# A change to a kernel

A Trainium2 kernel in Tile for eight cores. Each change is traced through the code before it is run; then its result is given, and at the end why.

## The inputs

From the reference program:

~~~python
D_MODEL = 1024
BATCH = 1
SEQ = 512
DEPTH = 1
GRID_W = 64
HEAD_DIM = 64
ATTN_HEADS = 8
ATTN_KV_HEADS = 2
ATTN_GROUP = ATTN_HEADS // ATTN_KV_HEADS
ROPE_THETA = 10000.0
Q_BLOCK = 128
HGRN_HEADS = 8
HGRN_KEY_DIM = 64
HGRN_VAL_DIM = 64
HGRN_CHUNK = 32
ATTN_WIDTH = ATTN_HEADS * HEAD_DIM
KV_WIDTH = ATTN_KV_HEADS * HEAD_DIM
HGRN_KW = HGRN_HEADS * HGRN_KEY_DIM
HGRN_VW = HGRN_HEADS * HGRN_VAL_DIM
D_FF = 2816
NORM_EPS = 1e-6
IN_SPLITS = (ATTN_WIDTH, KV_WIDTH, KV_WIDTH, HGRN_KW, HGRN_KW, HGRN_KW, HGRN_VW, HGRN_VW, D_MODEL, D_MODEL)
IN_WIDTH = 3 * KV_WIDTH + ATTN_WIDTH - KV_WIDTH + 3 * HGRN_KW + 2 * HGRN_VW + 2 * D_MODEL
kernel_name = "hybrid_gqa_axial_hgrn2_macaron"
_drawn_inputs = setup_float32
def setup_float32(seed: int = 0) -> dict:
    key = jax.random.key(0)
    ks = jax.random.split(key, 20)
    f32 = jnp.float32
    def w(k, shape, fan_in):
        return jax.random.normal(k, shape, f32) * (fan_in ** -0.5)
    def gain(k, shape):
        return 1.0 + 0.02 * jax.random.normal(k, shape, f32)
    return {
        "x": jax.random.normal(ks[0], (BATCH, SEQ, D_MODEL), f32),
        "ffn1_norm_g": gain(ks[1], (DEPTH, D_MODEL)),
        "ffn1_w_gate": w(ks[2], (DEPTH, D_MODEL, D_FF), D_MODEL),
        "ffn1_w_up": w(ks[3], (DEPTH, D_MODEL, D_FF), D_MODEL),
        "ffn1_w_down": w(ks[4], (DEPTH, D_FF, D_MODEL), D_FF),
        "mix_norm_g": gain(ks[5], (DEPTH, D_MODEL)),
        "w_in": w(ks[6], (DEPTH, D_MODEL, IN_WIDTH), D_MODEL),
        "q_norm_g": gain(ks[7], (DEPTH, HEAD_DIM)),
        "k_norm_g": gain(ks[8], (DEPTH, HEAD_DIM)),
        "hgrn_lb_logits": 0.1 * jax.random.normal(ks[9], (2, DEPTH + 1, HGRN_KW), f32),
        "hgrn_out_norm_g": gain(ks[10], (DEPTH, HGRN_VW)),
        "w_branch_attn": w(ks[11], (DEPTH, ATTN_WIDTH, D_MODEL), ATTN_WIDTH),
        "w_branch_hgrn": w(ks[12], (DEPTH, HGRN_VW, D_MODEL), HGRN_VW),
        "w_out": w(ks[13], (DEPTH, D_MODEL, D_MODEL), D_MODEL),
        "ffn2_norm_g": gain(ks[14], (DEPTH, D_MODEL)),
        "ffn2_w_gate": w(ks[15], (DEPTH, D_MODEL, D_FF), D_MODEL),
        "ffn2_w_up": w(ks[16], (DEPTH, D_MODEL, D_FF), D_MODEL),
        "ffn2_w_down": w(ks[17], (DEPTH, D_FF, D_MODEL), D_FF),
        "final_norm_g": gain(ks[18], (D_MODEL,)),
    }
def setup_float32(seed=0):
    import zlib
    import numpy as np
    out = dict(_drawn_inputs(seed))
    spreads = {}
    factors = {'ffn1_norm_g': 5.869,
     'mix_norm_g': 5.759,
     'q_norm_g': 8.0,
     'k_norm_g': 8.0,
     'hgrn_lb_logits': 8.0,
     'hgrn_out_norm_g': 8.0,
     'ffn2_norm_g': 7.548,
     'final_norm_g': 2.91}
    for name, (base, spread) in spreads.items():
        noise = np.random.default_rng([zlib.crc32(name.encode()), seed]).standard_normal(out[name].shape)
        drawn = base * np.exp(spread * noise) if base else spread * noise
        out[name] = __import__('jax').numpy.asarray(drawn.astype(out[name].dtype))
    for name, factor in factors.items():
        out[name] = (out[name] * factor).astype(out[name].dtype)
    return out
def setup_inputs():
    return {k: jnp.asarray(v).astype(jnp.bfloat16) for k, v in setup_float32(0).items()}
~~~

## The kernel

This version passes the check below. Parts that the changes do not touch are left out, as marked.

~~~python
import numpy as np
import ml_dtypes
import concourse.bass as bass
from concourse import mybir
from concourse.libnrt import PhysicalAddress, logical_to_physical_core_id, get_dma_mask_from_physical
BF = mybir.dt.bfloat16
F16 = mybir.dt.float16
F32 = mybir.dt.float32
AF = mybir.ActivationFunctionType
OP = mybir.AluOpType
AX = mybir.AxisListType
EPS = 1e-6
def input_shard_spec():
    w4 = ("core_b", "hbm")
    return {
        "x": (None, "core_a", None),
        "ffn1_w_gate": (None, None, w4), "ffn1_w_up": (None, None, w4), "ffn1_w_down": (None, w4, None),
        "ffn2_w_gate": (None, None, w4), "ffn2_w_up": (None, None, w4), "ffn2_w_down": (None, w4, None),
        "w_branch_attn": (None, None, "hbm"), "w_branch_hgrn": (None, None, "hbm"),
        "w_out": (None, "hbm", None),
        "hgrn_lb_logits": (None, None, "hbm"), "hgrn_out_norm_g": (None, "hbm"),
    }
def peer(arm, lg):
    base = arm.logical - arm.logical % 8
    ph = logical_to_physical_core_id(base + lg, arm.node_id_4)
    pa = PhysicalAddress.from_phys(ph, arm.node_id_4)
    return pa, get_dma_mask_from_physical(arm.pa.phys, ph)
def count(arm, lg):
    base = arm.logical - arm.logical % 8
    ph = logical_to_physical_core_id(base + lg, arm.node_id_4)
    return bin(get_dma_mask_from_physical(ph, arm.pa.phys)).count("1")
# ... lines 32 to 49 left out
def rope_consts():
    pos = np.arange(512, dtype=np.float32)
    inv = (np.float32(10000.0) ** (-np.arange(16, dtype=np.float32) / 16)).astype(np.float32)
    ang = np.concatenate([np.floor(pos / 64)[:, None] * inv, (pos % 64)[:, None] * inv], axis=1)
    return np.concatenate([np.cos(ang), np.sin(ang)], axis=1).astype(np.float32)
def kernel(tc, ins, outs):
    nc = tc.nc
    V, A, T, G, SP = nc.vector, nc.scalar, nc.tensor, nc.gpsimd, nc.sync
# ... lines 58 to 63 left out
    d_pair = nc.inline_tensor((np.tile(eye[:32, :32], (4, 4))).astype(np.float32), name="c_pair")
    d_rope = nc.inline_tensor(rope_consts(), name="c_rope")
    SYNC = mybir.DependencyInfo(mybir.DependencyClass.Sync, mybir.DependencyReason.DATA)
    with tc.sbuf_pool(name="w", bufs=1) as wp, tc.psum_pool(name="ps", bufs=5) as pp:
        def sb(shape, dt, name, tag=None):
            return wp.tile(shape, dt, name=name, tag=tag or name)
        def bank(name, dt=F32, hold=False):
            return pp.tile([128, 512] if dt == F32 else [128, 1024], dt, name=name, tag="hold" if hold else "bank", bufs=3 if hold else 5)
        gates = {}
        def load(out, in_, gate=None):
            d = SP.dma_start(out=out, in_=in_)
            if gate is not None:
                gates.setdefault(gate, []).append(d)
            return d
        def mark(gate, inst):
            for d in gates.pop(gate, ()):
                tc.add_manual_dep(d.ins, inst.ins.name, SYNC, reason="load window " + gate)
# ... lines 81 to 83 left out
        d1 = sb([128, 6, 1024], BF, "d1", tag="w2")
        ident = sb([128, 128], BF, "ident")
# ... lines 86 to 94 left out
        A.dma_start(out=ident[:], in_=d_id[:, :])
# ... lines 96 to 109 left out
        def wslice(o, w):
            for t_, o_, w_ in wsec.values():
                if o_ <= o < o_ + w_:
                    return t_[:, :, o - o_:o - o_ + w]
        wv = ins["w_in"][0].rearrange("(k p) n -> p k n", p=128)
        def load_in(dst, off, width, gate=None, part=None):
            lo, n = part or (0, width)
            load(wslice(dst, width)[:, :, lo:lo + n], wv[:, :, bass.ds(hh * width + off + lo, n)], gate)
# ... lines 118 to 137 left out
        hng = sb([128, 256], BF, "hng")
# ... lines 139 to 146 left out
        for t_, nm in ((wba, "w_branch_attn"), (wbh, "w_branch_hgrn")):
            load(t_[:, 0:2, :], ins[nm][0][bass.ds(hh * 256, 256), :].rearrange("(k p) n -> p k n", p=128), "g3")
            load(t_[:, 2:4, :], ins[nm][0][bass.ds((1 - hh) * 256, 256), :].rearrange("(k p) n -> p k n", p=128), "g3")
        wo = sb([128, 4, 1024], BF, "wo")
        wov = ins["w_out"][0].rearrange("(k p) n -> p k n", p=128)
        for k in range(0, 4, 2):
            load(wo[:, k:k + 2], wov[:, k:k + 2], "g3")
        g2v = ins["ffn2_w_gate"][0].rearrange("(k p) n -> p k n", p=128)
        u2v = ins["ffn2_w_up"][0].rearrange("(k p) n -> p k n", p=128)
        gu2 = sb([128, 2, 8, 704], BF, "gu2", tag="w0")
        for c in range(2):
            for i, v_ in enumerate((g2v, u2v)):
                load(gu2[:, i, :, 352 * c:352 * c + 352], v_[:, :, 352 * c:352 * c + 352], ("g3", "g4", "g5", "g6")[2 * c + i])
        d2 = sb([128, 6, 1024], BF, "d2", tag="w2")
        dd2 = ins["ffn2_w_down"][0]
        load(d2[:, 0:5, 0:512], dd2[0:640, 0:512].rearrange("(k p) n -> p k n", p=128), "g7")
        load(d2[0:64, 5, :], dd2[640:704, :], "g7")
        load(d2[:, 0:5, 512:1024], dd2[0:640, 512:1024].rearrange("(k p) n -> p k n", p=128), "g7")
        fng = sb([128, 256], BF, "fng")
        pairm = sb([128, 128], F32, "pairm")
        for c in range(4):
            load(fng[32 * c:32 * c + 32, :], ins["final_norm_g"][256 * c:256 * c + 256].partition_broadcast(32), "g7")
        load(pairm[:], d_pair[:, :], "g7")
        ra1 = [sb([128, 512], BF, f"ra1{n}") for n in range(2)]
        rb1 = [sb([128, 512], BF, f"rb1{n}") for n in range(2)]
# ... lines 172 to 175 left out
        r2 = [sb([128, 512], BF, f"r2{n}") for n in range(2)]
# ... lines 177 to 182 left out
        ones = sb([128, 128], F32, "ones")
        wu = sb([128, 512], BF, "wu")
        V.memset(wu[:], 0.0)
        G.memset(nhalf[:], -0.5)
        rc2 = sb([128, 3], F32, "rc2")
        re2 = sb([128, 3], F32, "re2")
        for i_, f_ in enumerate((1.0, 4.0)):
            G.memset(rc2[:, i_:i_ + 1], f_ / 1024)
            G.memset(re2[:, i_:i_ + 1], f_ * EPS)
        G.memset(ones[:], 1.0)
        G.memset(rs[:, :, :, :, 0:64], 0.0)
        G.memset(rs[:, :, :, :, 64:66], 1.0)
        G.memset(outb[0][:], 0.0)
        G.memset(outb[1][:], 0.0)
        def rstd_of(ss, n, scale, name, eng=None):
            o = sb([128, n], F32, name)
            (eng or G).tensor_scalar(out=o[:], in0=ss, scalar1=scale, scalar2=EPS, op0=OP.mult, op1=OP.add)
            G.tensor_tensor(out=o[:], in0=o[:], in1=nhalf[:, 0:n], op=OP.pow)
            return o
        with tc.collective(replica_groups=[list(range(8))],
                           shared_outs=[ra1[0][:], ra1[1][:], rb1[0][:], rb1[1][:], kv[:], rs[:], oa[:], oh[:], r2[0][:], r2[1][:], hxo[:], ryo[:], x2r[:], r3[0][:], r3[1][:], outb[0][:], outb[1][:]], sems=22) as cc, \
                tc.manual_schedule(engines={mybir.EngineType.PE, mybir.EngineType.Activation, mybir.EngineType.DVE, mybir.EngineType.Pool}):
            sem = cc.sems
            POOL = [mybir.EngineType.Pool]
            LAG, NLOC = 3, 5
# ... lines 208 to 210 left out
            def switch(lag=LAG):
                idx = len(sent)
                sent.append({})
                lo, done[0] = done[0], max(done[0], idx - lag + 1)
                for arm in tc.SwitchCoreId(POOL, n=128):
                    key = (arm.logical, arm.pa.phys)
                    for i_ in range(lo, idx - lag + 1):
                        drain(arm, key, i_)
                    yield (arm, idx, key)
            def drain(arm, key, i):
                if i >= 0 and sent[i].get(key):
                    n_, srcs = sent[i][key]
                    cc.wait_inc(local[i % NLOC], n_, acquire_for_writing=srcs, block_collective=True)
            def send(ctx, lg, dst, src, s):
                arm, idx, key = ctx
                pa, mask = peer(arm, lg)
                cc.remote_dma(dst, src, remote_sem=s, pid=pa.pnc, routing_id=pa.rid, dma_engine_mask=mask, local_sem=local[idx % NLOC])
                n_, srcs = sent[idx].get(key, (0, []))
                sent[idx][key] = (n_ + bin(mask).count("1"), srcs + [src])
            def warm(n, name, hold=True):
                b_ = bank(name, hold=hold)
                for _ in range(n):
                    T.matmul(b_[:], lhsT=wu[:, 0:128], rhs=wu[:], start=True, stop=True)
            blk = (V.partition_id() // 2) % 2
            warm(9, "wua")
            gp = bank("gp", BF)
            gains = sb([128, 24], F32, "gains")
            T.transpose(gp[:, 0:24], gain_r[:, :], ident[0:24, 0:24])
            A.activation(gains[:], gp[:, 0:24], AF.Copy)
            junk = sb([128, 1024], BF, "junk")
            junk2 = sb([128, 1024], BF, "junk2", tag="j2")
# ... lines 242 to 244 left out
            for j in range(2):
                for k in range(8):
                    o_ = 256 * (k % 4) + 128 * j
                    T.transpose(px[k // 4][:, o_:o_ + 128], xin[:, j, 128 * k:128 * k + 128], ident[:])
            for q_ in range(2):
                V.tensor_tensor(out=xT[:, 2 * q_:2 * q_ + 2].rearrange("p k j t -> p k (j t)"), in0=px[0][:, 512 * q_:512 * q_ + 512].rearrange("p (k t) -> p k t", k=2),
                                in1=gains[:, 2 * q_:2 * q_ + 2].unsqueeze(2).to_broadcast([128, 2, 256]), op=OP.mult)
            for k in range(4):
                A.activation(xT[:, 4 + k].rearrange("p j t -> p (j t)"), px[1][:, 256 * k:256 * k + 256], AF.Copy, scale=gains[:, 4 + k:5 + k])
            warm(3, "wub")
            A.activation(junk[:], xin[:, 0, :], AF.Square, accum_out=ss1[:, 0:1])
            V.scalar_tensor_tensor(out=junk2[:], in0=xin[:, 1, :], scalar=1.0, in1=xin[:, 1, :], op0=OP.mult, op1=OP.mult, accum_out=ss1[:, 1:2])
            rs1 = rstd_of(ss1[:], 2, 1.0 / 1024, "rs1")
            dg = sb([128, 2, 128], F32, "dg")
            for j in range(2):
                V.tensor_scalar(out=dg[:, j, :], in0=ident[:], scalar1=rs1[:, j:j + 1], scalar2=None, op0=OP.mult)
            R = sb([128, 256], F32, "R")
            hT = sb([128, 6, 256], BF, "hT", tag="b3")
            sg = sb([128, 6, 256], BF, "sg", tag="a3")
            gs = sb([128, 6, 256], F32, "gs", tag="g6")
            for c in range(3):
                blks = [(2 * c, 128), (2 * c + 1, 128 if c < 2 else 64)]
                bg = bank(f"bg{c}")
                bu = bank(f"bu{c}")
                parts = [(128, 2 * c, 2)] if c < 2 else [(128, 4, 1), (64, 5, 1)]
                vw = lambda b_, mw, m, nb_: b_[0:mw, 256 * (m - 2 * c):256 * (m - 2 * c) + 256 * nb_].rearrange("p (a t) -> p a t", a=nb_)
                rbc = lambda mw, nb_: R[0:mw, :].unsqueeze(1).to_broadcast([mw, nb_, 256])
                for w_, b_ in ((0, bg), (1, bu)):
                    for i, (m, mw) in enumerate(blks):
                        for k in range(8):
                            o_ = 128 * m
                            T.matmul(b_[0:mw, 256 * i:256 * i + 256], lhsT=gu1[:, w_, k, o_:o_ + mw], rhs=xT[:, k].rearrange("p j t -> p (j t)"),
                                     start=(k == 0), stop=(k == 7))
                    if c == 0 and w_ == 1:
# ... lines 279 to 300 left out
            p1 = sb([128, 2, 1024], BF, "p1", tag="a4")
            for j in range(2):
                for n in range(2):
                    c_ = slice(512 * n, 512 * n + 512)
                    bd = bank(f"bd{j}{n}", hold=True)
                    for m in range(6):
                        mw = 128 if m < 5 else 64
                        mm = T.matmul(bd[:], lhsT=hT[0:mw, m, 128 * j:128 * j + 128], rhs=d1[0:mw, m, 512 * n:512 * n + 512],
                                      start=(m == 0), stop=(j == 0 and m == 5))
                        if j == 1 and n == 0 and m == 0:
                            mark("g0", mm)
                    if j == 1:
                        T.matmul(bd[:], lhsT=ident[:], rhs=ra1[n][:], start=False, stop=True)
                    sc_ = 1.0 if j == 0 else 0.5
                    A.activation(p1[:, j, c_], bd[:], AF.Copy, scale=sc_)
                    for ctx in switch():
                        arm = ctx[0]
                        lg = arm.logical % 8
                        if j == 0:
                            send(ctx, lg ^ 2, ra1[n][:], p1[:, 0, c_], sem[0 if n == 0 else 13 + 6])
                            cc.wait_inc(sem[0 if n == 0 else 13 + 6], count(arm, lg ^ 2), acquire=[ra1[n][:]])
                        else:
                            send(ctx, lg ^ 1, rb1[n][:], p1[:, 1, c_], sem[1 if n == 0 else 12])
                            cc.wait_inc(sem[1 if n == 0 else 12], count(arm, lg ^ 1), acquire=[rb1[n][:]])
                if j == 0:
                    A.activation(lbt[:], lbd[:].rearrange("p a b -> p (a b)"), AF.Tanh, scale=0.5)
                    V.tensor_scalar(out=lbt[:], in0=lbt[:], scalar1=-0.25, scalar2=-0.25, op0=OP.mult, op1=OP.add)
            def col(s_, o, w):
                return s_[o // 512][:, o % 512:o % 512 + w] if isinstance(s_, list) else s_[:, o:o + w]
            def sum_exchange(srcs, gcol, name, gate=None, gate_at=0, halves=True):
                hx = sb([128, 8, 128], BF, name)
                bs = [bank(name + "a"), bank(name + "b")]
                bx = [bank(name + "c", hold=True), bank(name + "d", hold=True)]
                last = len(srcs) - 1
                for i, s_ in enumerate(srcs):
                    for q_ in range(2):
                        for k in range(4 * q_, 4 * q_ + 4):
                            mm = T.matmul(bs[q_][:, 128 * (k % 4):128 * (k % 4) + 128], lhsT=col(s_, 128 * k, 128), rhs=ident[:],
                                          start=(i == 0 and k % 4 == 0), stop=(i == last), skip_group_check=True)
                            if gate and i == gate_at and k == 0:
                                mark(gate, mm)
                        if i == last and q_ == 0 and halves:
                            T.matmul(bx[0][:], lhsT=ident[:], rhs=col(s_, 0, 512), start=False, stop=True, skip_group_check=True)
                    for q_ in range(2):
                        if not (i == last and q_ == 0 and halves):
                            T.matmul(bx[q_][:], lhsT=ident[:], rhs=col(s_, 512 * q_, 512), start=(i == 0), stop=(i == last), skip_group_check=True)
                for q_ in range(2):
                    V.tensor_tensor(out=hx[:, 4 * q_:4 * q_ + 4, :], in0=bs[q_][:].rearrange("p (k t) -> p k t", k=4),
                                    in1=gains[:, gcol + 4 * q_:gcol + 4 * q_ + 4].unsqueeze(2).to_broadcast([128, 4, 128]), op=OP.mult)
                ss = sb([128, 2], F32, name + "ss")
                for q_ in range(2):
                    A.activation(junk[:, 512 * q_:512 * q_ + 512], bx[q_][:], AF.Square, accum_out=ss[:, q_:q_ + 1])
                rr_ = sb([128, 2], F32, name + "r")
                V.scalar_tensor_tensor(out=rr_[:], in0=ss[:, 0:1].to_broadcast([128, 2]), scalar=ss[:, 1:2], in1=rc2[:, 0:2], op0=OP.add, op1=OP.mult)
                V.tensor_tensor(out=rr_[:], in0=rr_[:], in1=re2[:, 0:2], op=OP.add)
                G.tensor_tensor(out=rr_[:], in0=rr_[:], in1=nhalf[:, 0:2], op=OP.pow)
                xb = sb([128, 1024], BF, name + "x", tag="j2" if name == "hx2" else name + "x")
                return hx, rr_, xb, bx
            hx1, rx2, x1, bx1 = sum_exchange([xin[:, 1, :], p1[:, 1, :], rb1], 8, "hx1", "g1", 1)
            rx, rxh = rx2[:, 0:1], rx2[:, 1:2]
            def proj(o, w, b_, lo=0):
                for k in range(8):
                    mm = T.matmul(b_[:, lo:lo + w], lhsT=hx1[:, k, :], rhs=wslice(o, w)[:, k, :], start=(k == 0), stop=(k == 7))
                return mm
# ... lines 365 to 398 left out
            def rope(E_, lo, n, tb):
                a_ = akq[:, lo:lo + n, :]
                if tb == 0:
                    E_.tensor_tensor(out=ra[:, lo:lo + n, :], in0=a_, in1=ropeA[:, tb, :].unsqueeze(1).to_broadcast([128, n, 64]), op=OP.mult)
                for half in range(2):
                    E_.tensor_tensor(out=rb[:, lo:lo + n, 32 * half:32 * half + 32], in0=akq[:, lo:lo + n, 32 - 32 * half:64 - 32 * half],
                                     in1=ropeB[:, tb, 32 * half:32 * half + 32].unsqueeze(1).to_broadcast([128, n, 32]), op=OP.mult)
# ... lines 406 to 446 left out
            def kmm(d, p):
                bk = bank(f"bk{d}{p}")
                mm = T.matmul(bk[:], lhsT=lf[:, 256 * d + 128 * p:256 * d + 128 * p + 128], rhs=hcs[:, d, 0:512], start=True, stop=True)
                A.activation(eK[:, d, p, :], bk[:], AF.Exp)
                return mm
# ... lines 452 to 490 left out
            mx = sb([128, 4], F32, "mx")
# ... lines 492 to 495 left out
            P = sb([128, 4, 512], F16, "P", tag="a4")
            PT = sb([128, 4, 4, 128], F16, "PT", tag="b4")
            q12 = sb([128, 2, 2, 2, 128], BF, "q12", tag="q12x")
            kK = sb([128, 2, 2, 4, 128], BF, "kK", tag="g6")
            bg_ = bank("pg", hold=True)
            proj(1408, 256, bg_)
            eg = sb([128, 256], F32, "eg", tag="ehx")
            A.activation(eg[:], bg_[:, 0:256], AF.Exp, scale=nrx[:, 0:1])
            A.activation(eg[:], eg[:], AF.Ln, bias=1.0)
            A.activation(eg[:], eg[:], AF.Exp, scale=-1.0)
            def kq(d):
                for p in range(2):
                    V.tensor_tensor(out=kK[:, d, p], in0=eK[:, d, p, :].rearrange("q (n s) -> q n s", n=4),
                                    in1=qkT[:, 2 + 2 * d + p, :].unsqueeze(1).to_broadcast([128, 4, 128]), op=OP.mult)
                    (V if d == 0 else G).tensor_tensor(out=q12[:, d, p], in0=eQ[:, d, p, :].rearrange("q (a t) -> q a t", a=2),
                                    in1=qkT[:, p, :].unsqueeze(1).to_broadcast([128, 2, 128]), op=OP.mult)
            bsa = []
            def score(hd):
                e, p = hd % 2, hd // 2
                b_ = bank(f"sa{hd}")
                bsa.append(b_)
                T.matmul(b_[:], lhsT=qT[64 * e:64 * e + 64, p, :], rhs=kv[64 * e:64 * e + 64, :, 0:128], start=True, stop=True)
                V.tensor_reduce(out=mx[:, hd:hd + 1], in_=b_[:], axis=AX.X, op=OP.max)
            def nbexp(pr):
                V.scalar_tensor_tensor(out=nb[:, 2 * pr:2 * pr + 2], in0=mx[:, 2 * pr:2 * pr + 2], scalar=-1.0, in1=qsc[:, 2 * pr:2 * pr + 2], op0=OP.mult, op1=OP.mult)
                for hd in range(2 * pr, 2 * pr + 2):
                    A.activation(P[:, hd, :], bsa[hd][:], AF.Exp, scale=qsc[:, hd:hd + 1], bias=nb[:, hd:hd + 1], accum_out=sums[:, hd:hd + 1])
            st = sb([128, 2, 2, 64], F32, "st")
            S = sb([128, 2, 2, 64], BF, "S")
            def dec(i):
                return rs[:, i, :, :, 64:65].to_broadcast([128, 2, 2, 64])
            V.tensor_scalar(out=qsc[:], in0=rq[:], scalar1=0.125, scalar2=None, op0=OP.mult)
            kq(0)
            score(0)
            score(1)
            sc = [bank("sce"), bank("sco")]
            def smm(d):
                for p in range(2):
                    for n in range(4):
                        for e in range(2):
                            i = 2 * p + d
                            T.matmul(sc[e][:, 128 * i + 32 * n:128 * i + 32 * n + 32], lhsT=kK[64 * e:64 * e + 64, d, p, n, :],
                                     rhs=q12[64 * e:64 * e + 64, d, p, 0, 32 * n:32 * n + 32], start=True, stop=True)
            smm(0)
            nbexp(0)
            score(2)
            kq(1)
            G.tensor_tensor(out=st[:], in0=rs[:, 0, :, :, 0:64], in1=dec(1), op=OP.mult)
            G.tensor_tensor(out=st[:], in0=st[:], in1=rs[:, 1, :, :, 0:64], op=OP.add)
            G.tensor_tensor(out=st[:], in0=st[:], in1=dec(2), op=OP.mult)
            G.tensor_tensor(out=S[:], in0=st[:], in1=rs[:, 2, :, :, 0:64], op=OP.add)
            sgn = sb([128, 256], F32, "sgn", tag="sgx")
            V.scalar_tensor_tensor(out=sgn[:], in0=bg_[:, 0:256], scalar=rx, in1=eg[:], op0=OP.mult, op1=OP.mult)
            G.tensor_tensor(out=sgn[:], in0=sgn[:], in1=hng[:], op=OP.mult)
            bga = bank("pga", hold=True)
            proj(1664, 512, bga)
            score(3)
            smm(1)
            nbexp(1)
            sT = sb([128, 2, 2, 2, 128], BF, "sT", tag="thx")
            def mask(e):
                V.scalar_tensor_tensor(out=sT[:, e].rearrange("q p d t -> q p (d t)"), in0=sc[e][:].rearrange("q (p x) -> q p x", p=2), scalar=1e30,
                                       in1=msk[:].rearrange("q d t -> q (d t)").unsqueeze(1).to_broadcast([128, 2, 256]), op0=OP.min, op1=OP.mult)
            def pt(pr):
                bt = bank(f"bt{pr}", F16)
                for i in range(8):
                    hd, j = 2 * pr + i // 4, i % 4
                    T.transpose(bt[:, 128 * i:128 * i + 128], P[:, hd, 128 * j:128 * j + 128], ident16[:])
                return bt
            mask(0)
            mask(1)
            bgb = bank("pgb", hold=True)
            def gbh(lo):
                for k in range(lo, lo + 4):
                    T.matmul(bgb[:], lhsT=hx1[:, k, :], rhs=wslice(2176, 512)[:, k, :], start=(k == 0), stop=(k == 7))
            gbh(0)
            bt0 = pt(0)
            V.tensor_copy(PT[:, 0:2].rearrange("q a b c -> q (a b c)"), bt0[:])
            bh = [bank("bhe"), bank("bho")]
            for e in range(2):
                for p in range(2):
                    hd = 2 * p + e
                    o_ = bh[e][:, 64 * p:64 * p + 64]
                    for d in range(2):
                        T.matmul(o_, lhsT=sT[:, e, p, d, :], rhs=hi[:, 64 * hd:64 * hd + 64], start=(d == 0 and p == 0), stop=False, skip_group_check=True)
            for p in range(2):
                for e in range(2):
                    for d in range(2):
                        mm = T.matmul(bh[e][:, 64 * p:64 * p + 64], lhsT=q12[64 * e:64 * e + 64, d, p, 1, :], rhs=S[64 * e:64 * e + 64, d, p, :],
                                      start=False, stop=(d == 1), skip_group_check=True)
            so = sb([128, 2, 2, 64], F32, "so")
            sso = sb([128, 4], F32, "sso")
            of = sb([128, 2, 2, 64], F32, "of", tag="ehx")
            bhv = [bh[e][:, 0:128].rearrange("q (p x) -> q p x", p=2) for e in range(2)]
            for e in range(2):
                A.activation(so[:, :, e, :], bhv[e], AF.Square)
            V.tensor_reduce(out=sso[:], in_=so[:].rearrange("q a b c -> q (a b) c"), axis=AX.X, op=OP.add)
            ro = rstd_of(sso[:], 4, 1.0 / 64, "ro", V)
            for e in range(2):
                V.tensor_tensor(out=of[:, :, e, :], in0=bhv[e], in1=sgn[:].rearrange("q (p e x) -> q p e x", p=2, e=2)[:, :, e, :], op=OP.mult)
            bt1 = pt(1)
            gbh(4)
            A.activation(PT[:, 2:3].rearrange("q a b c -> q (a b c)"), bt1[:, 0:512], AF.Copy)
            A.preload_act_table_set("silu_and_others")
            V.tensor_copy(PT[:, 3:4].rearrange("q a b c -> q (a b c)"), bt1[:, 512:1024])
            V.reciprocal(rsum[:], sums[:])
            bo = bank("bo")
            for hd in range(4):
                for j in range(4):
                    T.matmul(bo[:, 64 * hd:64 * hd + 64], lhsT=PT[:, hd, j, :], rhs=kv[:, j, 128:192], start=(j == 0), stop=(j == 3))
            warm(2, "wuc")
            og = sb([128, 256], BF, "og")
            V.tensor_tensor(out=og[:].rearrange("q (a b) -> q a b", a=4), in0=of[:].rearrange("q a b c -> q (a b) c"), in1=ro[:].unsqueeze(2).to_broadcast([128, 4, 64]), op=OP.mult)
            ob = sb([128, 4, 64], BF, "ob")
            V.tensor_tensor(out=ob[:], in0=bo[:, 0:256].rearrange("q (a b) -> q a b", a=4), in1=rsum[:].unsqueeze(2).to_broadcast([128, 4, 64]), op=OP.mult)
            ph = bank("pho", BF)
            for p in range(2):
                T.transpose(ph[:, 128 * p:128 * p + 128], og[:, 128 * p:128 * p + 128], ident[:])
            V.tensor_copy(oh[:, 0:2, :].rearrange("q a b -> q (a b)"), ph[:, 0:256])
            for ctx in switch():
# ... lines 616 to 620 left out
            for p in range(2):
                T.transpose(po[:, 128 * p:128 * p + 128], ob[:, 2 * p:2 * p + 2, :].rearrange("q a b -> q (a b)"), ident[:])
            V.tensor_copy(oa[:, 0:2, :].rearrange("q a b -> q (a b)"), po[:, 0:256])
            for ctx in switch():
                arm = ctx[0]
                lg = arm.logical % 8
                send(ctx, lg ^ 1, oa[:, 2:4, :], oa[:, 0:2, :], sem[4])
                cc.wait_inc(sem[4], count(arm, lg ^ 1), acquire=[oa[:, 2:4, :]])
            tga = sb([128, 512], BF, "tga")
            A.activation(tga[:], bga[:], AF.Tanh, scale=rxh)
            tgb = sb([128, 512], BF, "tgb")
            A.activation(tgb[:], bgb[:], AF.Tanh, scale=rxh)
            warm(4, "wud")
            ya = bank("ya")
            yh = bank("yh")
            for b_, o_, w_ in ((yh, oh, wbh), (ya, oa, wba)):
                for k in range(4):
                    mm = T.matmul(b_[:], lhsT=o_[:, k, :], rhs=w_[:, k, :], start=(k == 0), stop=(k == 3))
                    if k == 0 and b_ is yh:
                        mark("g4", mm)
            m1 = sb([128, 512], BF, "m1", tag="ex")
            m2 = sb([128, 512], BF, "m2", tag="kx")
            V.scalar_tensor_tensor(out=m2[:], in0=tgb[:], scalar=1.0, in1=yh[:], op0=OP.add, op1=OP.mult)
            for q_ in range(2):
                V.scalar_tensor_tensor(out=m1[:, 256 * q_:256 * q_ + 256], in0=tga[:, 256 * q_:256 * q_ + 256], scalar=1.0, in1=ya[:, 256 * q_:256 * q_ + 256], op0=OP.add, op1=OP.mult)
            pm = [bank("pma"), bank("pmb")]
            mT = sb([128, 4, 128], BF, "mT")
            for q_ in range(2):
                for k in range(2 * q_, 2 * q_ + 2):
                    for i, m_ in enumerate((m2, m1)):
                        T.matmul(pm[q_][:, 128 * (k % 2):128 * (k % 2) + 128], lhsT=m_[:, 128 * k:128 * k + 128], rhs=ident[:],
                                 start=(i == 0), stop=(i == 1))
                A.activation(mT[:, 2 * q_:2 * q_ + 2].rearrange("q a b -> q (a b)"), pm[q_][:, 0:256], AF.Copy, scale=0.5)
            p2 = sb([128, 1024], BF, "p2", tag="q12x")
            for n in range(2):
                bw = bank(f"bw{n}")
                for k in range(4):
                    mm = T.matmul(bw[:], lhsT=mT[:, k, :], rhs=wo[:, k, 512 * n:512 * n + 512], start=(k == 0), stop=(k == 3))
                A.activation(p2[:, 512 * n:512 * n + 512], bw[:], AF.Copy)
                for ctx in switch():
                    arm = ctx[0]
                    lg = arm.logical % 8
                    send(ctx, lg ^ 1, r2[n][:], p2[:, 512 * n:512 * n + 512], sem[6 + 5 * n])
                    cc.wait_inc(sem[6 + 5 * n], count(arm, lg ^ 1), acquire=[r2[n][:]])
            mark("g5", mm)
            hx2, ry2, x2, bx2 = sum_exchange([x1, p2, r2], 16, "hx2", "g6", 2)
            ry = ry2[:, 0:1]
            for ctx in switch():
                arm = ctx[0]
                lg = arm.logical % 8
                send(ctx, lg ^ 2, hxo[:], hx2[:], sem[7])
                cc.wait_inc(sem[7], count(arm, lg ^ 2), acquire=[hxo[:]])
            for q_ in range(2):
                V.tensor_copy(x2[:, 512 * q_:512 * q_ + 512], bx2[q_][:])
            ry8 = sb([128, 8], F32, "ry8")
            V.tensor_copy(ry8[:], ry.to_broadcast([128, 8]))
            for ctx in switch():
# ... lines 678 to 682 left out
                for t_ in (2 * h, 2 * h + 1):
                    for q_ in range(4):
                        send(ctx, (lg & 4) | t_, x2r[32 * q_:32 * q_ + 32, b, :], x2[32 * t_:32 * t_ + 32, 256 * q_:256 * q_ + 256], sem[10])
                cc.wait_inc(sem[8], count(arm, lg ^ 2), acquire=[ryo[:]])
                cc.wait_inc(sem[10], sum(4 * count(arm, (lg & 4) | (2 * b_) | ((lg & 3) >> 1)) for b_ in range(2)), acquire=[x2r[:]])
            s2 = sb([128, 2, 704], BF, "s2", tag="a3")
            h2 = sb([128, 2, 704], BF, "h2", tag="hcsx")
            h2T = [sb([128, 2, 4, 128], BF, "h2Ta", tag="b3"), sb([128, 2, 2, 128], BF, "h2Tb")]
            def gu(j, o, w, mid=None):
                hx, r_ = ((hxo, ryo[:, 0:1]), (hx2, ry))[j]
                bb_ = [bank(f"bg2{j}{o}"), bank(f"bu2{j}{o}")]
                for i in range(2):
                    for k in range(8):
                        mm = T.matmul(bb_[i][:, 0:w], lhsT=hx[:, k, :], rhs=gu2[:, i, k, o:o + w], start=(k == 0), stop=(k == 7))
                    if i == 0:
                        A.activation(s2[:, j, o:o + w], bb_[0][:, 0:w], AF.Silu, scale=r_)
                        if mid:
                            mid()
                V.scalar_tensor_tensor(out=h2[:, j, o:o + w], in0=bb_[1][:, 0:w], scalar=r_, in1=s2[:, j, o:o + w], op0=OP.mult, op1=OP.mult)
                return mm
            def tr(j, lo):
                bt2 = bank(f"bt2{j}{lo}", BF)
                slot = bass.ds(blk if j == 1 else 1 - blk, 1)
                if lo == 0:
                    for m in range(4):
                        T.transpose(bt2[:, 128 * m:128 * m + 128], h2[:, j, 128 * m:128 * m + 128], ident[:])
                    V.tensor_copy(h2T[0][:, slot, :, :].rearrange("q o a b -> q (o a b)"), bt2[:, 0:512])
                else:
                    T.transpose(bt2[:, 0:128], h2[:, j, 512:640], ident[:])
                    T.transpose(bt2[0:64, 128:256], h2[:, j, 640:704], ident[:])
                    V.tensor_copy(h2T[1][:, slot, 0, :].rearrange("q o b -> q (o b)"), bt2[:, 0:128])
                    V.tensor_copy(h2T[1][0:64, slot, 1, :].rearrange("q o b -> q (o b)"), bt2[0:64, 128:256])
            p3 = sb([128, 2, 1024], BF, "p3", tag="a4")
            fin = [None, None]
            rz = [None, None]
            y = [sb([128, 256], BF, f"y{i}") for i in range(2)]
            def down(j, n, after=None):
                bd2 = bank(f"bd2{j}{n}", hold=True)
                for m in range(6):
                    mw = 128 if m < 5 else 64
                    l_ = h2T[0][:, j, m, :] if m < 4 else h2T[1][0:mw, j, m - 4, :]
                    T.matmul(bd2[:], lhsT=l_, rhs=d2[0:mw, m, 512 * n:512 * n + 512], start=(m == 0), stop=(m == 5))
                    if after and m == 2:
                        after()
                A.activation(p3[:, j, 512 * n:512 * n + 512], bd2[:], AF.Copy, scale=0.5)
                for ctx in switch():
                    arm = ctx[0]
                    lg = arm.logical % 8
                    for t_ in range(4):
                        for q_ in (2 * n, 2 * n + 1):
                            send(ctx, (lg & 4) | t_, r3[j][32 * q_:32 * q_ + 32, lg & 3, :],
                                 p3[32 * t_:32 * t_ + 32, j, 256 * q_:256 * q_ + 256], sem[(9, 20)[j]])
                    if n == 1:
                        cc.wait_inc(sem[(9, 20)[j]], sum(4 * count(arm, (lg & 4) | t_) for t_ in range(4)), acquire=[r3[j][:]])
            def fin_a(j):
                fin[j] = bank(f"fin{j}")
                T.matmul(fin[j][:, 0:256], lhsT=ident[:], rhs=x2r[:, j, :], start=True, stop=False)
                for t_ in range(4):
                    T.matmul(fin[j][:, 0:256], lhsT=ident[:], rhs=r3[j][:, t_, :], start=False, stop=(t_ == 3))
            def fin_b(j):
                ssf = sb([128, 1], F32, f"ssf{j}")
                A.activation(junk[:, 0:256], fin[j][:, 0:256], AF.Square, accum_out=ssf[:])
                pss = bank(f"pss{j}")
                T.matmul(pss[:, 0:1], lhsT=pairm[:], rhs=ssf[:], start=True, stop=True)
                rz_ = rstd_of(pss[:, 0:1], 1, 1.0 / 1024, f"rz{j}", V)
                V.scalar_tensor_tensor(out=y[j][:], in0=fin[j][:, 0:256], scalar=rz_[:, 0:1], in1=fng[:], op0=OP.mult, op1=OP.mult)
                for ctx in switch():
                    arm = ctx[0]
                    lg = arm.logical % 8
                    t_ = lg & 3
                    for q_ in range(4):
# ... lines 754 to 756 left out
            ov = outs[0][0].rearrange("(a j p) c -> j a p c", a=2, j=2)
            mm = gu(1, 0, 352)
            mark("g7", mm)
            gu(1, 352, 352)
            gu(0, 0, 512, mid=lambda: tr(1, 0))
            tr(1, 4)
            gu(0, 512, 192, mid=lambda: tr(0, 0))
            tr(0, 4)
            down(0, 0)
            down(0, 1)
            down(1, 0)
            down(1, 1, after=lambda: fin_a(0))
            fin_b(0)
            for a_ in range(2):
# ... lines 771 to 776 left out
            for a_ in range(2):
                (SP if a_ == 0 else A).dma_start(out=ov[1, a_], in_=outb[1][:, a_, :])
~~~

## The check

Each version is built for the chip and then run in the instruction-level simulator with its race detector on. The run must end, and the outputs must be finite and agree with the reference within bounds. A version can fail by a data race, a semaphore race, a deadlock, NaN or inf, wrong values, a read of memory that it has not written, or a refusal by the build. The simulator fills memory that was never written with NaN and refuses most reads of bytes that still belong to an earlier tile. Tile gives a tile its slot at its first write; tiles of one tag take their slots in the order in which the code first writes them, while other ready work may be reordered; a deadlock over slots is found when the kernel is built.

## Change 1, to the kernel above

~~~diff
--- before.py
+++ after.py
@@ -156,7 +156,7 @@
         gu2 = sb([128, 2, 8, 704], BF, "gu2", tag="w0")
         for c in range(2):
             for i, v_ in enumerate((g2v, u2v)):
-                load(gu2[:, i, :, 352 * c:352 * c + 352], v_[:, :, 352 * c:352 * c + 352], ("g3", "g4", "g5", "g6")[2 * c + i])
+                load(gu2[:, i, :, 352 * c:352 * c + 352], v_[:, :, 352 * c:352 * c + 352], ("g4", "g4", "g5", "g5")[2 * c + i])
         d2 = sb([128, 6, 1024], BF, "d2", tag="w2")
         dd2 = ins["ffn2_w_down"][0]
         load(d2[:, 0:5, 0:512], dd2[0:640, 0:512].rearrange("(k p) n -> p k n", p=128), "g7")
@@ -190,6 +190,9 @@
             G.memset(rc2[:, i_:i_ + 1], f_ / 1024)
             G.memset(re2[:, i_:i_ + 1], f_ * EPS)
         G.memset(ones[:], 1.0)
+        epsb = sb([128, 1], F32, "epsb")
+        G.memset(epsb[:], EPS)
+        V.memset(d1[64:128, 5, :], 0.0)
         G.memset(rs[:, :, :, :, 0:64], 0.0)
         G.memset(rs[:, :, :, :, 64:66], 1.0)
         G.memset(outb[0][:], 0.0)
@@ -198,6 +201,11 @@
             o = sb([128, n], F32, name)
             (eng or G).tensor_scalar(out=o[:], in0=ss, scalar1=scale, scalar2=EPS, op0=OP.mult, op1=OP.add)
             G.tensor_tensor(out=o[:], in0=o[:], in1=nhalf[:, 0:n], op=OP.pow)
+            return o
+        def lrstd(ss, n, scale, name):
+            o = sb([128, n], F32, name)
+            A.activation(o[:], ss, AF.Ln, scale=scale, bias=epsb[:, 0:1])
+            A.activation(o[:], o[:], AF.Exp, scale=-0.5)
             return o
         with tc.collective(replica_groups=[list(range(8))],
                            shared_outs=[ra1[0][:], ra1[1][:], rb1[0][:], rb1[1][:], kv[:], rs[:], oa[:], oh[:], r2[0][:], r2[1][:], hxo[:], ryo[:], x2r[:], r3[0][:], r3[1][:], outb[0][:], outb[1][:]], sems=22) as cc, \
@@ -229,8 +237,7 @@
                 sent[idx][key] = (n_ + bin(mask).count("1"), srcs + [src])
             def warm(n, name, hold=True):
                 b_ = bank(name, hold=hold)
-                for _ in range(n):
-                    T.matmul(b_[:], lhsT=wu[:, 0:128], rhs=wu[:], start=True, stop=True)
+                return [T.matmul(b_[:], lhsT=wu[:, 0:128], rhs=wu[:], start=True, stop=True) for _ in range(n)][0]
             blk = (V.partition_id() // 2) % 2
             warm(9, "wua")
             gp = bank("gp", BF)
@@ -260,6 +267,7 @@
                 V.tensor_scalar(out=dg[:, j, :], in0=ident[:], scalar1=rs1[:, j:j + 1], scalar2=None, op0=OP.mult)
             R = sb([128, 256], F32, "R")
             hT = sb([128, 6, 256], BF, "hT", tag="b3")
+            V.memset(hT[64:128, 5, :], 0.0)
             sg = sb([128, 6, 256], BF, "sg", tag="a3")
             gs = sb([128, 6, 256], F32, "gs", tag="g6")
             for c in range(3):
@@ -304,8 +312,7 @@
                     c_ = slice(512 * n, 512 * n + 512)
                     bd = bank(f"bd{j}{n}", hold=True)
                     for m in range(6):
-                        mw = 128 if m < 5 else 64
-                        mm = T.matmul(bd[:], lhsT=hT[0:mw, m, 128 * j:128 * j + 128], rhs=d1[0:mw, m, 512 * n:512 * n + 512],
+                        mm = T.matmul(bd[:], lhsT=hT[:, m, 128 * j:128 * j + 128], rhs=d1[:, m, 512 * n:512 * n + 512],
                                       start=(m == 0), stop=(j == 0 and m == 5))
                         if j == 1 and n == 0 and m == 0:
                             mark("g0", mm)
@@ -510,12 +517,13 @@
                     (V if d == 0 else G).tensor_tensor(out=q12[:, d, p], in0=eQ[:, d, p, :].rearrange("q (a t) -> q a t", a=2),
                                     in1=qkT[:, p, :].unsqueeze(1).to_broadcast([128, 2, 128]), op=OP.mult)
             bsa = []
-            def score(hd):
+            def score(hd, hold=False):
                 e, p = hd % 2, hd // 2
-                b_ = bank(f"sa{hd}")
+                b_ = bank(f"sa{hd}", hold=hold)
                 bsa.append(b_)
                 T.matmul(b_[:], lhsT=qT[64 * e:64 * e + 64, p, :], rhs=kv[64 * e:64 * e + 64, :, 0:128], start=True, stop=True)
-                V.tensor_reduce(out=mx[:, hd:hd + 1], in_=b_[:], axis=AX.X, op=OP.max)
+            def maxof(hd):
+                V.tensor_reduce(out=mx[:, hd:hd + 1], in_=bsa[hd][:], axis=AX.X, op=OP.max)
             def nbexp(pr):
                 V.scalar_tensor_tensor(out=nb[:, 2 * pr:2 * pr + 2], in0=mx[:, 2 * pr:2 * pr + 2], scalar=-1.0, in1=qsc[:, 2 * pr:2 * pr + 2], op0=OP.mult, op1=OP.mult)
                 for hd in range(2 * pr, 2 * pr + 2):
@@ -537,21 +545,25 @@
                             T.matmul(sc[e][:, 128 * i + 32 * n:128 * i + 32 * n + 32], lhsT=kK[64 * e:64 * e + 64, d, p, n, :],
                                      rhs=q12[64 * e:64 * e + 64, d, p, 0, 32 * n:32 * n + 32], start=True, stop=True)
             smm(0)
+            score(2)
+            score(3, True)
+            maxof(0)
+            maxof(1)
             nbexp(0)
-            score(2)
+            sgn = sb([128, 256], F32, "sgn", tag="sgx")
+            V.scalar_tensor_tensor(out=sgn[:], in0=bg_[:, 0:256], scalar=rx, in1=eg[:], op0=OP.mult, op1=OP.mult)
+            G.tensor_tensor(out=sgn[:], in0=sgn[:], in1=hng[:], op=OP.mult)
             kq(1)
             G.tensor_tensor(out=st[:], in0=rs[:, 0, :, :, 0:64], in1=dec(1), op=OP.mult)
             G.tensor_tensor(out=st[:], in0=st[:], in1=rs[:, 1, :, :, 0:64], op=OP.add)
             G.tensor_tensor(out=st[:], in0=st[:], in1=dec(2), op=OP.mult)
             G.tensor_tensor(out=S[:], in0=st[:], in1=rs[:, 2, :, :, 0:64], op=OP.add)
-            sgn = sb([128, 256], F32, "sgn", tag="sgx")
-            V.scalar_tensor_tensor(out=sgn[:], in0=bg_[:, 0:256], scalar=rx, in1=eg[:], op0=OP.mult, op1=OP.mult)
-            G.tensor_tensor(out=sgn[:], in0=sgn[:], in1=hng[:], op=OP.mult)
+            smm(1)
+            maxof(2)
+            maxof(3)
+            nbexp(1)
             bga = bank("pga", hold=True)
             proj(1664, 512, bga)
-            score(3)
-            smm(1)
-            nbexp(1)
             sT = sb([128, 2, 2, 2, 128], BF, "sT", tag="thx")
             def mask(e):
                 V.scalar_tensor_tensor(out=sT[:, e].rearrange("q p d t -> q p (d t)"), in0=sc[e][:].rearrange("q (p x) -> q p x", p=2), scalar=1e30,
@@ -583,21 +595,21 @@
                     for d in range(2):
                         mm = T.matmul(bh[e][:, 64 * p:64 * p + 64], lhsT=q12[64 * e:64 * e + 64, d, p, 1, :], rhs=S[64 * e:64 * e + 64, d, p, :],
                                       start=False, stop=(d == 1), skip_group_check=True)
+            bt1 = pt(1)
+            gbh(4)
+            A.activation(PT[:, 2:3].rearrange("q a b c -> q (a b c)"), bt1[:, 0:512], AF.Copy)
+            V.tensor_copy(PT[:, 3:4].rearrange("q a b c -> q (a b c)"), bt1[:, 512:1024])
             so = sb([128, 2, 2, 64], F32, "so")
             sso = sb([128, 4], F32, "sso")
             of = sb([128, 2, 2, 64], F32, "of", tag="ehx")
             bhv = [bh[e][:, 0:128].rearrange("q (p x) -> q p x", p=2) for e in range(2)]
             for e in range(2):
-                A.activation(so[:, :, e, :], bhv[e], AF.Square)
-            V.tensor_reduce(out=sso[:], in_=so[:].rearrange("q a b c -> q (a b) c"), axis=AX.X, op=OP.add)
-            ro = rstd_of(sso[:], 4, 1.0 / 64, "ro", V)
+                for p in range(2):
+                    A.activation(so[:, p, e, :], bhv[e][:, p, :], AF.Square, accum_out=sso[:, 2 * p + e:2 * p + e + 1])
+            ro = lrstd(sso[:], 4, 1.0 / 64, "ro")
             for e in range(2):
                 V.tensor_tensor(out=of[:, :, e, :], in0=bhv[e], in1=sgn[:].rearrange("q (p e x) -> q p e x", p=2, e=2)[:, :, e, :], op=OP.mult)
-            bt1 = pt(1)
-            gbh(4)
-            A.activation(PT[:, 2:3].rearrange("q a b c -> q (a b c)"), bt1[:, 0:512], AF.Copy)
             A.preload_act_table_set("silu_and_others")
-            V.tensor_copy(PT[:, 3:4].rearrange("q a b c -> q (a b c)"), bt1[:, 512:1024])
             V.reciprocal(rsum[:], sums[:])
             bo = bank("bo")
             for hd in range(4):
@@ -627,17 +639,15 @@
                 send(ctx, lg ^ 1, oa[:, 2:4, :], oa[:, 0:2, :], sem[4])
                 cc.wait_inc(sem[4], count(arm, lg ^ 1), acquire=[oa[:, 2:4, :]])
             tga = sb([128, 512], BF, "tga")
-            A.activation(tga[:], bga[:], AF.Tanh, scale=rxh)
             tgb = sb([128, 512], BF, "tgb")
             A.activation(tgb[:], bgb[:], AF.Tanh, scale=rxh)
-            warm(4, "wud")
+            A.activation(tga[:], bga[:], AF.Tanh, scale=rxh)
+            mark("g4", warm(4, "wud"))
             ya = bank("ya")
             yh = bank("yh")
             for b_, o_, w_ in ((yh, oh, wbh), (ya, oa, wba)):
                 for k in range(4):
                     mm = T.matmul(b_[:], lhsT=o_[:, k, :], rhs=w_[:, k, :], start=(k == 0), stop=(k == 3))
-                    if k == 0 and b_ is yh:
-                        mark("g4", mm)
             m1 = sb([128, 512], BF, "m1", tag="ex")
             m2 = sb([128, 512], BF, "m2", tag="kx")
             V.scalar_tensor_tensor(out=m2[:], in0=tgb[:], scalar=1.0, in1=yh[:], op0=OP.add, op1=OP.mult)
@@ -662,8 +672,7 @@
                     lg = arm.logical % 8
                     send(ctx, lg ^ 1, r2[n][:], p2[:, 512 * n:512 * n + 512], sem[6 + 5 * n])
                     cc.wait_inc(sem[6 + 5 * n], count(arm, lg ^ 1), acquire=[r2[n][:]])
-            mark("g5", mm)
-            hx2, ry2, x2, bx2 = sum_exchange([x1, p2, r2], 16, "hx2", "g6", 2)
+            hx2, ry2, x2, bx2 = sum_exchange([x1, p2, r2], 16, "hx2", "g5", 1)
             ry = ry2[:, 0:1]
             for ctx in switch():
                 arm = ctx[0]
@@ -686,7 +695,9 @@
                 cc.wait_inc(sem[8], count(arm, lg ^ 2), acquire=[ryo[:]])
                 cc.wait_inc(sem[10], sum(4 * count(arm, (lg & 4) | (2 * b_) | ((lg & 3) >> 1)) for b_ in range(2)), acquire=[x2r[:]])
             s2 = sb([128, 2, 704], BF, "s2", tag="a3")
-            h2 = sb([128, 2, 704], BF, "h2", tag="hcsx")
+            h2 = sb([128, 2, 768], BF, "h2", tag="hcsx")
+            G.memset(h2[:, :, 704:768], 0.0)
+            G.memset(d2[64:128, 5, :], 0.0)
             h2T = [sb([128, 2, 4, 128], BF, "h2Ta", tag="b3"), sb([128, 2, 2, 128], BF, "h2Tb")]
             def gu(j, o, w, mid=None):
                 hx, r_ = ((hxo, ryo[:, 0:1]), (hx2, ry))[j]
@@ -708,10 +719,9 @@
                         T.transpose(bt2[:, 128 * m:128 * m + 128], h2[:, j, 128 * m:128 * m + 128], ident[:])
                     V.tensor_copy(h2T[0][:, slot, :, :].rearrange("q o a b -> q (o a b)"), bt2[:, 0:512])
                 else:
-                    T.transpose(bt2[:, 0:128], h2[:, j, 512:640], ident[:])
-                    T.transpose(bt2[0:64, 128:256], h2[:, j, 640:704], ident[:])
-                    V.tensor_copy(h2T[1][:, slot, 0, :].rearrange("q o b -> q (o b)"), bt2[:, 0:128])
-                    V.tensor_copy(h2T[1][0:64, slot, 1, :].rearrange("q o b -> q (o b)"), bt2[0:64, 128:256])
+                    for m in range(2):
+                        T.transpose(bt2[:, 128 * m:128 * m + 128], h2[:, j, 512 + 128 * m:640 + 128 * m], ident[:])
+                    V.tensor_copy(h2T[1][:, slot, :, :].rearrange("q o a b -> q (o a b)"), bt2[:, 0:256])
             p3 = sb([128, 2, 1024], BF, "p3", tag="a4")
             fin = [None, None]
             rz = [None, None]
@@ -719,9 +729,8 @@
             def down(j, n, after=None):
                 bd2 = bank(f"bd2{j}{n}", hold=True)
                 for m in range(6):
-                    mw = 128 if m < 5 else 64
-                    l_ = h2T[0][:, j, m, :] if m < 4 else h2T[1][0:mw, j, m - 4, :]
-                    T.matmul(bd2[:], lhsT=l_, rhs=d2[0:mw, m, 512 * n:512 * n + 512], start=(m == 0), stop=(m == 5))
+                    l_ = h2T[0][:, j, m, :] if m < 4 else h2T[1][:, j, m - 4, :]
+                    T.matmul(bd2[:], lhsT=l_, rhs=d2[:, m, 512 * n:512 * n + 512], start=(m == 0), stop=(m == 5))
                     if after and m == 2:
                         after()
                 A.activation(p3[:, j, 512 * n:512 * n + 512], bd2[:], AF.Copy, scale=0.5)
@@ -744,7 +753,7 @@
                 A.activation(junk[:, 0:256], fin[j][:, 0:256], AF.Square, accum_out=ssf[:])
                 pss = bank(f"pss{j}")
                 T.matmul(pss[:, 0:1], lhsT=pairm[:], rhs=ssf[:], start=True, stop=True)
-                rz_ = rstd_of(pss[:, 0:1], 1, 1.0 / 1024, f"rz{j}", V)
+                rz_ = lrstd(pss[:, 0:1], 1, 1.0 / 1024, f"rz{j}")
                 V.scalar_tensor_tensor(out=y[j][:], in0=fin[j][:, 0:256], scalar=rz_[:, 0:1], in1=fng[:], op0=OP.mult, op1=OP.mult)
                 for ctx in switch():
                     arm = ctx[0]
@@ -761,6 +770,7 @@
             gu(0, 0, 512, mid=lambda: tr(1, 0))
             tr(1, 4)
             gu(0, 512, 192, mid=lambda: tr(0, 0))
+            A.preload_act_table_set("natural_log_exp_and_others")
             tr(0, 4)
             down(0, 0)
             down(0, 1)
~~~

### Trace

1. Hunks, in order.
 - gu2 loads: gates become g4, g4, g5, g5 (tag w0).
 - New `epsb` [128,1] F32, and a DVE memset of `d1[64:128, 5, :]` (tag w2).
 - New `lrstd`: Ln then Exp on ScalarE.
 - `warm` returns its first matmul.
 - DVE memset of `hT[64:128, 5, :]` (tag b3).
 - The ffn1 down matmul uses K=128 for m=5.
 - `score` loses its reduce and gains `hold`; `maxof` is new.
 - The score/smm/nbexp/sgn sequence is reordered, with sa3 in tag hold.
 - bt1, gbh(4) and the PT copies move ahead of the squares; `sso` comes from accum_out, `ro` from `lrstd`.
 - tga and tgb swap; g4 is marked on wud.
 - g5 is marked inside sum_exchange at i=1.
 - h2 widens to 768 columns; Pool memsets h2's tail and `d2[64:128, 5, :]`.
 - `tr` and `down` use full 128-row blocks; `rz_` comes from `lrstd`; one table preload is added.

2. Gates. `gates.setdefault` keys are strings and `mark` pops them. For c=0 both gu2 loads wait on the first wud matmul; for c=1 both wait on the matmul at i=1, k=0 of the second exchange. The first reader of gu2 is `gu(1, 0, 352)`, after both marks on PE. Does any marked matmul need gu2? wud reads `wu`; the exchange reads p2 and ident. Neither does, so no cycle. g6 no longer has a printed load or mark.

3. d1 memset. It is traced after the d2 loads, which share tag w2 (bufs=1). Does that put d1's write after its release? The d1 matmuls are also traced after those loads, and a release depends on all of a tile's accessors, so d2 takes the slot only after memset and matmuls. Partitions 64..127 of block 5 are disjoint from the 64 rows of real weights. d1's load lines are left out.

4. hT block 5. For c=2, parts end with `(64, 5, 1)`, so rows 64..127 were unwritten; `V.memset(hT[64:128, 5, :], 0.0)` fills all 256 columns before the loop. The matmul then multiplies zero by zero there: no NaN, same sum. The writes of hT's other rows are partly left out.

5. Bank tag, 5 slots. The new PE order writes sa0, sa1, sce, sco, sa2 before `nbexp(0)`: five live at once. Is there a sixth? sa3 goes to hold, so none. No older bank tile has a printed read after this point, so the fifth slot needs nothing behind `maxof(0)`.

6. Hold tag, 3 slots. The order is pg, sa3, pga, pgb, wuc, wud. pg, sa3, pga fill three. pgb needs pg or sa3 back: pg's last reader is the sgn op, now before kq(1); sa3's is the exp in `nbexp(1)`. Neither waits on pgb. wuc takes the other, wud takes wuc's slot, and pga and pgb end at tga and tgb before hx2c and hx2d. This closes.

7. Cross-engine order around the scores.
 - DVE: kq(0), maxof 0 and 1, nb, sgn, kq(1), maxof 2 and 3, nb.
 - Pool: sgn*hng, q12 for d=1, then st.
 - PE: sa0, sa1, smm(0), sa2, sa3, smm(1), pga.

 smm(1) needs kK from DVE and q12[:, 1] from Pool; those need sgn, which needs eg, issued on ScalarE before any P exp. maxof(2) needs only sa2. No engine waits on its own later work. `mx[:, 2:4]` is written before the second nb.

8. Norm of the HGRN output. `so[:, p, e, :]` takes accum_out column 2p+e; the old reduce flattened (a b) with a=p, b=e, also 2p+e. All four columns are written. `lrstd` gives exp(-0.5*ln(ss/64 + 1e-6)), which is the old power. Is the bias defined? `G.memset(epsb[:], EPS)` comes earlier. For `rz_` the input is PSUM, which ScalarE may read. The Trainium skill puts Ln and Exp in `natural_log_exp_and_others` and measures exp error up to 165 ULP in [1,2), small against bf16 outputs. The preload follows the last Silu on ScalarE; the silu preload follows ro's Exp.

9. h2 and h2T. The last transpose reads columns 512+128 = 640 to 768, of which 704..767 are zeroed for both j. Both transposes fill 128 partitions of bt2[:, 0:256], and the single copy writes all 256 elements of the dynamic slot, so `h2T[1][:, j, 1, :]` is fully written for both j. Rows 64..127 are zero. h2 is now 2*768*2 = 3072 bytes against 2816; hcs's size is left out, so growth is at most 256 bytes and the total cannot be formed.

10. d2 memset on Pool. Could it hang? d2's first write in the code is a load gated on g7, the last matmul of `gu(1, 0, 352)`. If the memset must wait for that, Pool stalls there. That matmul needs hx2, gu2 and two banks, whose earlier readers are DVE or ScalarE. The Pool work it rests on (such as the exchange sends) lies ahead of the memset. The h2 memset, which gives DVE its slot, also precedes it on Pool. So Pool resumes. If instead the memset takes the slot itself, it waits only for d1's readers, finished in ffn1.

11. Does the d2 memset collide with a load? The printed loads cover blocks 0..4 and `d2[0:64, 5, :]`; the memset covers partitions 64..127 of block 5, all 1024 columns. They are disjoint, and together they define every row `down` reads. GpSimd touches only SBUF here, so it is legal.

12. Partition starts. The memsets of block 5 start at 64, a quadrant boundary, with 64 rows; the K=128 matmuls start at 0. Shapes of lhsT and rhs agree at 128 rows.

13. Weighing. No fault followed from the steps. The riskiest new access is the Pool memset of d2 ahead of its gated loads; it is closed because `mark("g7", mm)` sits on a matmul that needs nothing Pool does afterwards. Residual risk is SBUF space and the left-out hold or bank users. The forecast is that the version passes.

Verdict before the run: it passes the check (chance of passing: 86 in 100).

### Result

The version passed the check.

## Why change 1 passed

A near version read memory that it had not written, or went out of bounds:

~~~text
concourse.bass_interp.WorkerFailure: Worker process crashed during simulation: 1 (exit code 1), 2 (exit code 1), 3 (exit code 1), 4 (exit code 1), 5 (exit code 1), 6 (exit code 1), 7 (exit code 1), 8 (exit code 1)
Worker 1 raised RuntimeError: Attempt to read data for psum tensor bu2_362 (id: 12) accessed memory that's potentially conflicting with
- bg0_282 (line 71, id: 6)
(The other workers' errors are in this exception's `raised`, and on stderr.)
~~~

From that version to this one:

~~~diff
--- before.py
+++ after.py
@@ -524,5 +524,5 @@
                 T.matmul(b_[:], lhsT=qT[64 * e:64 * e + 64, p, :], rhs=kv[64 * e:64 * e + 64, :, 0:128], start=True, stop=True)
             def maxof(hd):
-                V.tensor_reduce(out=mx[:, hd:hd + 1], in_=b_[:], axis=AX.X, op=OP.max)
+                V.tensor_reduce(out=mx[:, hd:hd + 1], in_=bsa[hd][:], axis=AX.X, op=OP.max)
             def nbexp(pr):
                 V.scalar_tensor_tensor(out=nb[:, 2 * pr:2 * pr + 2], in0=mx[:, 2 * pr:2 * pr + 2], scalar=-1.0, in1=qsc[:, 2 * pr:2 * pr + 2], op0=OP.mult, op1=OP.mult)
~~~

The change could most easily have broken in the split of `score` into `score` and `maxof`. The reduce used to stand inside `score`, where the local `b_` was the bank just filled. Once moved out, it has to find its bank by head, and `in_=bsa[hd][:]` does that: `bsa.append(b_)` runs in the order 0, 1, 2, 3, so index and head agree, and each bank has its matmul before its `maxof`.

The near version kept `in_=b_[:]` in `maxof`, which has no local `b_`. Python then takes the name from `kernel`, where the ffn1 loop `for w_, b_ in ((0, bg), (1, bu))` last bound it to the `bu` of c=2. That fits the message: a read for psum tensor `bu2_362` met bytes that conflict with `bg0_282`, an earlier tile of the same five-slot tag. For c=2 the second block is 64 wide, so columns 256 to 511 of that `bu` are written on partitions 0 to 63 only, while `b_[:]` reads all 128; the rest was never written as `bu2` and still counts as the earlier tile's. The message does not name the instruction, but the two versions differ only in the `maxof` line and the repaired one passes, so the refused reader is that reduce. The deciding rule, a refusal to read bytes of another tile, comes from the message and the stated check; the name binding comes from the code.

On a chip, the near version's reduce would take maxima from another tile's bank; not run.

The trace in hindsight. The forecast was right. Step 5 touched the deciding point when it said that no older bank tile has a printed read after this point; step 7's "maxof(2) needs only sa2" rests on `bsa[hd]`. The trace did not name the moved reduce as a risk, and step 13 named the d2 memset instead.

Recounted: step 5's five live banks (sa0, sa1, sce, sco, sa2), step 6's three holds, and step 9's 3072 against 2816 bytes stand. Step 10 offered two branches for d2's slot without choosing; the pass settles that the build finds no deadlock there, not which branch holds. Steps 3, 4 and 9 rested in part on left-out lines.

To carry over. When an operation is moved out of a helper into a new one, check that every name it reads is bound there; in nested Python functions a lost local can silently resolve to an outer variable that holds a much earlier tile.
